# A change to a kernel

A Trainium2 kernel in Tile. Each change is traced through the code before it is run; then its result is given, and at the end why.

## The inputs

From the reference program:

~~~python
D_MODEL = 1024
BATCH = 1
SEQ = 512
DEPTH = 2
HEAD_DIM = 64
EPS = 1e-6
LRU_WIDTH = D_MODEL // 2
LRU_BLOCKS = 8
LRU_BLOCK = LRU_WIDTH // LRU_BLOCKS
LRU_CONV = 4
LRU_C = 8.0
SB_HEADS = 8
SB_WIDTH = SB_HEADS * HEAD_DIM
Q_BLOCK = 128
N_EVEN_SPLITS = 5
SWA_HEADS = D_MODEL // HEAD_DIM
SWA_KV_HEADS = 4
SWA_GROUP = SWA_HEADS // SWA_KV_HEADS
WINDOW = 128
D_FF = 2816
FFN_CONV = 3
N_EVEN = (DEPTH + 1) // 2
N_ODD = DEPTH // 2
kernel_name = "hybrid_rglru_stickbreak_swasink_convffn"
_drawn_inputs = setup_inputs
def setup_inputs(seed: int = 0) -> dict:
    key = jax.random.key(seed)
    ks = iter(jax.random.split(key, 40))
    def nrm(shape, scale):
        return jax.random.normal(next(ks), shape, jnp.float32) * scale
    d = D_MODEL
    u = jax.random.uniform(next(ks), (N_EVEN, LRU_WIDTH), jnp.float32, minval=0.9, maxval=0.999)
    a0 = u ** (1.0 / LRU_C)
    lam = jnp.log(a0) - jnp.log1p(-a0)
    return {
        "x": nrm((BATCH, SEQ, d), 1.0),
        "c": nrm((BATCH, d), 1.0),
        "ada_w": nrm((DEPTH, d, 6 * d), 0.5 * d ** -0.5),
        "ada_b": nrm((DEPTH, 6 * d), 0.02),
        "norm_mix_g": 1.0 + nrm((DEPTH, d), 0.02),
        "norm_ffn_g": 1.0 + nrm((DEPTH, d), 0.02),
        "ev_w_in": nrm((N_EVEN, d, N_EVEN_SPLITS * LRU_WIDTH), d ** -0.5),
        "ev_conv_w": nrm((N_EVEN, LRU_CONV, LRU_WIDTH), LRU_CONV ** -0.5),
        "ev_conv_b": nrm((N_EVEN, LRU_WIDTH), 0.02),
        "ev_wa": nrm((N_EVEN, LRU_BLOCKS, LRU_BLOCK, LRU_BLOCK), LRU_BLOCK ** -0.5),
        "ev_ba": nrm((N_EVEN, LRU_WIDTH), 0.02),
        "ev_wx": nrm((N_EVEN, LRU_BLOCKS, LRU_BLOCK, LRU_BLOCK), LRU_BLOCK ** -0.5),
        "ev_bx": nrm((N_EVEN, LRU_WIDTH), 0.02),
        "ev_lam": lam,
        "ev_qn_g": 1.0 + nrm((N_EVEN, HEAD_DIM), 0.02),
        "ev_kn_g": 1.0 + nrm((N_EVEN, HEAD_DIM), 0.02),
        "ev_w_out": nrm((N_EVEN, LRU_WIDTH + SB_WIDTH, d), (LRU_WIDTH + SB_WIDTH) ** -0.5),
        "od_w_in": nrm((N_ODD, d, (SWA_HEADS + 2 * SWA_KV_HEADS) * HEAD_DIM), d ** -0.5),
        "od_qn_g": 1.0 + nrm((N_ODD, HEAD_DIM), 0.02),
        "od_kn_g": 1.0 + nrm((N_ODD, HEAD_DIM), 0.02),
        "od_sinks": nrm((N_ODD, SWA_HEADS), 1.0),
        "od_w_out": nrm((N_ODD, SWA_HEADS * HEAD_DIM, d), (SWA_HEADS * HEAD_DIM) ** -0.5),
        "ffn_w_gate": nrm((DEPTH, d, D_FF), d ** -0.5),
        "ffn_w_up": nrm((DEPTH, d, D_FF), d ** -0.5),
        "ffn_conv_w": nrm((DEPTH, FFN_CONV, D_FF), FFN_CONV ** -0.5),
        "ffn_conv_b": nrm((DEPTH, D_FF), 0.02),
        "ffn_w_down": nrm((DEPTH, D_FF, d), D_FF ** -0.5),
    }
def setup_inputs(seed=0):
    import zlib
    import numpy as np
    out = dict(_drawn_inputs(seed))
    spreads = {}
    factors = {'norm_mix_g': 8.0,
     'norm_ffn_g': 6.561,
     'ev_conv_b': 3.915,
     'ev_ba': 8.0,
     'ev_bx': 8.0,
     'ev_qn_g': 8.0,
     'ev_kn_g': 8.0,
     'od_qn_g': 8.0,
     'od_kn_g': 8.0,
     'od_sinks': 64.0,
     'ffn_conv_b': 8.0}
    for name, (base, spread) in spreads.items():
        noise = np.random.default_rng([zlib.crc32(name.encode()), seed]).standard_normal(out[name].shape)
        drawn = base * np.exp(spread * noise) if base else spread * noise
        out[name] = __import__('jax').numpy.asarray(drawn.astype(out[name].dtype))
    for name, factor in factors.items():
        out[name] = (out[name] * factor).astype(out[name].dtype)
    return out
~~~

## The kernel

This version passes the check below. Parts that the changes do not touch are left out, as marked.

~~~python
from contextlib import ExitStack
import numpy as np
import concourse.bass as bass
import concourse.tile as tile
from concourse import mybir
from concourse._compat import with_exitstack
F32 = mybir.dt.float32
F32R = mybir.dt.float32r
BF16 = mybir.dt.bfloat16
AF = mybir.ActivationFunctionType
ALU = mybir.AluOpType
P = 128
S = 512
D = 1024
KC = D // P
# ... lines 16 to 24 stand in the diff
_COLS = {}
_n = 0
# ... lines 27 to 34 left out
NCOLS = _n
UNITS = {}
# ... lines 37 to 45 stand in the diff
NUNITS = _u
L0_OUT_STEPS = (5, 6, 8, 9)
L1_Q_STEPS = (1, 3, 5, 7)
L1_OUT_STEPS = (11, 13, 15, 17)
ADA_STEPS = (0, 1, 2, 1, 1)
# ... lines 51 to 57 stand in the diff
    wpool = ctx.enter_context(tc.tile_pool(name="wpool", bufs=4))
    work = ctx.enter_context(tc.tile_pool(name="work", bufs=2))
    pmm = ctx.enter_context(tc.tile_pool(name="pmm", bufs=4, space=bass.MemoryType.PSUM))
    paux = ctx.enter_context(tc.tile_pool(name="paux", bufs=8 - 4, space=bass.MemoryType.PSUM))
    def mm_bank(name):
        return pmm.tile([P, 512], F32, tag="mm", name=name)
    def aux_bank(name):
        return paux.tile([P, 512], F32, tag="aux", name=name)
    def bank(sel, name):
        return aux_bank(name) if sel else mm_bank(name)
    def raw_tile(name):
        return wpool.tile([P, 1024], F32, tag="raw", name=name, bufs=3)
    def pin(i):
        return tc.keep_in_program_order(i)
# ... lines 72 to 77 left out
    hh, hl = h_tiles("h0")
# ... lines 79 to 107 left out
        A.activation(dst, tv, AF.Sqrt, bias=epst)
        V.reciprocal(dst, dst)
    def head_spread(b, d, c):
        e = work.tile([P, NB, P], F32, tag="sq", name=f"e_{c}")
        ev = e.rearrange("p t (i k) -> p t i k", i=2)
        src = d[:, :, c, 0:2].unsqueeze(3).to_broadcast([P, NB, 2, 64])
        A.activation(ev, src, AF.Copy)
        for t in range(NB):
            PE.matmul(b[:, t * P:(t + 1) * P], e[:, t], ident, start=True, stop=True)
    def C(name, i=0, w=1):
# ... lines 118 to 140 stand in the diff
        for i, key in enumerate(keys):
            pending.remove(key)
            spare[key] = prep(key, into=[t[:, i] for t in tiles])
    def prefetch(ahead, pin=lambda i: i):
        while pending and len(ready) < ahead:
            key = pending.pop(0)
            ready[key] = prep(key, None, pin)
    def take(key, ahead=3, pin=lambda i: i):
        if key in spare:
            return spare.pop(key)
        prefetch(1, pin)
        r = ready.pop(key)
# ... lines 153 to 159 stand in the diff
    def copy(on_act, dst, src):
        if on_act:
            A.activation(dst, src, AF.Copy)
        else:
            V.tensor_copy(dst, src)
    def mm3(out, whi, wlo, rhi, rlo, first, last):
        PE.matmul(out, whi, rhi, start=first, stop=False)
        PE.matmul(out, whi, rlo, start=False, stop=False)
        return PE.matmul(out, wlo, rhi, start=False, stop=last)
    ada = const.tile([P, 2, 48], F32, name="ada")
    gs = const.tile([P, 4, KC], F32, name="gs")
    ada_q = [(l, s, m) for l in range(2) for s in (1, 0, 2, 4, 3, 5) for m in range(8)][16:]
    def ada_load(l, s, m):
        t = wpool.tile([P, 1024], F32, tag="adaw", name=f"adaw_{l}_{s}_{m}", bufs=2)
        nc.sync.dma_start(t, adaw[l, s * 8 + m])
        return t
    def ada_col(l, s, m, t):
        return V.tensor_tensor_reduce(
            out=t, in0=t, in1=c_s, scale=1.0, scalar=C(f"ada_b{l}", s * 8 + m),
            op0=ALU.mult, op1=ALU.add, accum_out=ada[:, l, s * 8 + m:s * 8 + m + 1])
    def ada_step(n=1):
        for _ in range(n):
            if ada_q:
                q = ada_q.pop(0)
                t = ada_load(*q)
                with tc.high_priority(offset=-100):
                    pin(ada_col(*q, t))
    def ada_need(l, s):
        while any(q[0] == l and q[1] == s for q in ada_q):
            ada_step()
    def ada_ap(l, s, m, w=1):
        return ada[:, l, s * 8 + m:s * 8 + m + w]
    def make_gs(l, ffn, m=0, w=KC):
# ... lines 193 to 196 left out
    class Norm:
        def __init__(self, l, ffn):
# ... lines 199 to 204 stand in the diff
                return
            s = work.tile([P, S], F32, tag="sq", name=f"sq_{self.tag}_{m}_{sl.start}")
            pin(A.activation(s[:, sl], x[:, m, sl], AF.Square))
            V.tensor_tensor(out=self.acc[:, sl], in0=self.acc[:, sl], in1=s[:, sl], op=ALU.add)
        def rstd(self, sl, parts=None, pin=lambda i: i, b=None):
# ... lines 210 to 219 left out
        def spread(self, pin=lambda i: i):
# ... lines 221 to 224 left out
        def keep(self, b, sl, pin=lambda i: i):
# ... lines 226 to 228 left out
        def chunk(self, m, sl, r=None, pin=lambda i: i, between=lambda: None, then=lambda w: None):
            l, ffn = self.l, self.ffn
            t = work.tile([P, S], F32, tag="ht", name=f"ht_{self.tag}_{m}_{sl.start}")
# ... lines 232 to 234 left out
            sh = ada_ap(l, 3 if ffn else 0, m)
            pin(A.activation(hh[:, m, sl], t[:, sl], AF.Identity, bias=sh))
# ... lines 237 to 242 stand in the diff
                b = self.spread(pin)
                for m in range(KC):
                    self.chunk(m, sl, b)
        def start(self, sl, pin=lambda i: i):
            with tc.high_priority():
                self.rstd(sl, None, pin)
    def preload(func):
        pin(A.activation(dummy, epst, func))
    def proj(bank, w, sl=FULL):
        for k in range(KC):
            ws = slice(k * P, (k + 1) * P)
            mm3(bank[:, sl], w[0][:, ws], w[1][:, ws], hh[:, k, sl], hl[:, k, sl], k == 0, k == KC - 1)
    def add_x(bank, l, s, m, sl):
        V.scalar_tensor_tensor(out=x[:, m, sl], in0=bank[:, sl], scalar=ada_ap(l, s, m), in1=x[:, m, sl],
                               op0=ALU.mult, op1=ALU.add)
# ... lines 258 to 263 stand in the diff
    k2 = [pers.tile([P, 4, S], F32R, name=f"k0_{i}") for i in range(2)]
    kl = [pers.tile([P, 4, S], F32R, name=f"kl0_{i}") for i in range(2)]
# ... lines 266 to 289 left out
    nrm = Norm(0, 0)
# ... lines 291 to 293 left out
        for _ in range(n):
# ... lines 295 to 299 left out
            s = wpool.tile([P, 2, S], F32, tag="whi", name=f"sq0_{m}")
# ... lines 301 to 322 left out
            whi, wlo = (wpool.tile([P, 1024], F32R, tag=n, name=f"{n}_0") for n in ("whi", "wlo"))
            pin(V.tensor_copy(whi, raw))
            return whi, wlo, raw
        whi, wlo, raw = nrm.chunk(0, FULL, rb, pin, first_weights, lambda w:
                                  pin(V.tensor_tensor(out=w[1], in0=w[2], in1=w[0].bitcast(F32), op=ALU.subtract)))
        nrm.keep(rb, FULL, pin)
    def rg_tile(name):
        return pers.tile([P, S], F32, tag="rg", name=name, bufs=8)
    banks = [bank(b >= 4, f"qk{b}") for b in range(8)]
# ... lines 332 to 356 left out
    qlo = keep.tile([P, 4, S], F32R, tag="y0", name="qlo")
    st, done = None, []
    for pair in ((0, 1), (4, 5), (2, 3), (6, 7)):
# ... lines 360 to 362 left out
            s[b] = work.tile([P, S], F32, tag="ht" if b < 4 else "sq", name=f"sqk_{b}", bufs=2)
# ... lines 364 to 374 left out
    for dst, src in ((q2[1][64:128], q2[0][64:128]), (q2[1][0:64], qlo[64:128]), (q2[0][64:128], qlo[0:64])):
        nc.gpsimd.dma_start(dst, src)
    for l in range(2):
        pin(V.scalar_tensor_tensor(out=gg[:, l:l + 1], in0=C(f"qg{l}"), scalar=0.125, in1=C(f"kg{l}"),
                                   op0=ALU.mult, op1=ALU.mult))
    head_columns(rkq, st, 4, "0")
    V.tensor_scalar(out=nrq, in0=rkq, scalar1=-1.0, scalar2=None, op0=ALU.mult)
# ... lines 382 to 384 left out
        kn = work.tile([P, S], F32, tag="ht", name=f"kn_{c}")
        V.scalar_tensor_tensor(out=kn, in0=kraw[c], scalar=gg[:, 0:1], in1=b, op0=ALU.mult, op1=ALU.mult)
        split(k2[0][:, c], kl[0][:, c], kn)
    for k_ in (k2, kl):
        for dst, src in ((k_[1][64:128], k_[0][64:128]), (k_[1][0:64], k_[0][64:128]), (k_[0][64:128], k_[0][0:64])):
# ... lines 390 to 393 left out
    for pair in ((0, 1), (2, 3)):
        r, ig, a, xc, bg, ge = {}, {}, {}, {}, {}, {}
# ... lines 396 to 404 left out
        for c in pair:
            xh, xl = (xcs[:, c % 2, i] for i in range(2))
# ... lines 407 to 414 stand in the diff
                mm3(pb, gwh[:, q * P:(q + 1) * P], gwl[:, q * P:(q + 1) * P], xh, xl, True, True)
# ... lines 416 to 441 left out
    vb = [mm_bank(f"v{t}") for t in range(NB)]
# ... lines 443 to 452 left out
    slots = [wts[0][:, o:o + 1280] for o in (0, 1280, 2560)] + [wts[1][:, 2048 + o:2048 + o + 1280] for o in (0,)]
# ... lines 454 to 507 left out
    def out_m(w, l, m, srch, srcl, sl=FULL, mid=None):
# ... lines 509 to 516 left out
    def out_unit(w, l, u, srch, srcl, sl=FULL, nrm=None):
# ... lines 518 to 521 left out
    def tail(nrm, run, ms, before=lambda: None):
        for m in ms:
            run(m, HALVES[0])
            nrm.square(m, HALVES[0], pin)
        preload(AF.Sqrt)
        before()
        def spread(i):
            pin(i)
            nrm.half(HALVES[0], pin)
        cut = len(ms) // 2
        for m in ms[:cut]:
            last = run(m, HALVES[1])
        pin(last)
        nrm.start(HALVES[0], pin)
        for m in ms[:cut]:
            nrm.square(m, HALVES[1], pin)
        for m in ms[cut:]:
            run(m, HALVES[1], spread if m == ms[-1] else None)
# ... lines 540 to 545 stand in the diff
            out_unit(take(unit(f"l{l}_outB", u)), l, u, srch, srcl, FULL, nrm)
        ws = [take(unit(f"l{l}_outB", u), 1 if u < 3 else 2) for u in (2, 3)]
        tail(nrm, lambda m, sl, mid=None: out_m(ws[m // 2 - 2], l, m, srch, srcl, sl, mid), (4, 5, 6, 7))
        return nrm
    at, ao = 2, 3
# ... lines 551 to 568 left out
    def proj2(pairs, sl):
        for k in range(KC):
# ... lines 571 to 649 stand in the diff
                for s in (1, 2):
                    V.scalar_tensor_tensor(out=t[:, s:], in0=bg[:, :S - s], scalar=C(f"fw{l}", (2 - s) * 22 + f),
                                           in1=t[:, s:], op0=ALU.mult, op1=ALU.add)
                A.activation(t, t, AF.Silu)
                def close():
                    V.scalar_tensor_tensor(out=t, in0=bu, scalar=sign, in1=t, op0=ALU.mult, op1=ALU.mult)
# ... lines 656 to 697 stand in the diff
                        base[0].left += 1
                        base[1].left += 1
                def room(self):
                    n, r = rings[self.tag]
                    return len(r) < n or r[-n].left == 0
# ... lines 703 to 709 stand in the diff
                    if self.t is None and self.base is None:
# ... lines 711 to 726 left out
                def prep(self):
                    if self.w is not None:
                        return
                    self.sum()
                    rings["w"][1].append(Held(self))
                    n = self.width
                    hi, lo = (wpool.tile([P, 1024], F32R, tag=t, name=f"{t}_{self.name}") for t in ("whi", "wlo"))
                    split(hi[:, :n], lo[:, :n], self.t[:, :n])
                    self.w = hi, lo
                    self.left -= 1
            class Held:
                def __init__(self, item):
# ... lines 739 to 761 stand in the diff
                        m = [PE.matmul(out, w[a][:, o:o + P], b[c][:, k], start=slot in "AEF" and k + a + c == 0,
# ... lines 763 to 765 left out
                    if j == 0:
# ... lines 767 to 776 stand in the diff
                        V.tensor_tensor(out=x[:, HI], in0=y[:, LO], in1=s["p5"][:, LO], op=ALU.add)
                    elif slot == "B":
                        V.tensor_tensor(out=y[:, HI], in0=y[:, LO], in1=s["p5"][:, LO], op=ALU.add)
                    elif slot == "C":
                        s["close"] = finish(PAIRS[i] + j, x, y, -1.0)
                    elif slot == "D":
# ... lines 783 to 789 stand in the diff
                    o = slice(k * P, (k + 1) * P)
                    mm3(b, w[0][:, o], w[1][:, o], ah[8 * gi + k], al[8 * gi + k], k == 0, k == 7)
                add_x(b, l, 5, m, FULL)
# ... lines 793 to 798 left out
            def down_rest(w):
                for m in range(4):
                    for k in range(2):
# ... lines 802 to 829 stand in the diff
            order.append((tails[0], lambda w: down_part(1, w), True))
# ... lines 831 to 841 stand in the diff
                        it.load()
                n = 0
                for it, _, _ in order[c:]:
                    if it.plus is not None or it.base is not None:
                        n += 1
                        if n > 4:
                            break
                        if not it.sums:
                            if it.base is None and it.t is None or it.base and not (
# ... lines 851 to 868 stand in the diff
        ada_need(1, 0)
        make_gs(1, 0)
    def kv_start():
        kb = [mm_bank(f"k1_{c}") for c in range(2)]
        vb = [bank(t >= 2, f"v1_{t}") for t in range(NB)]
        kw = [take(unit("l1_k", c), 1, pin) for c in range(2)]
        vw = [take(unit("l1_v", u)) for u in range(2)]
        for sl in HALVES:
# ... lines 877 to 881 left out
            for t in (0, 1) if sl is HALVES[0] else (2, 3):
                ts = slice(t * P, (t + 1) * P)
                for k in range(KC):
                    w, ws = vw[k // 4], slice(k % 4 * 256, (k % 4 + 1) * 256)
                    mm3(vb[t][:, :256], hh[:, k, ts], hl[:, k, ts], w[0][:, ws], w[1][:, ws], k == 0, k == KC - 1)
# ... lines 887 to 895 stand in the diff
    oh, ol = q2
    kh, kl = kept("k1", [P, 4, S])
# ... lines 898 to 902 left out
    s = [work.tile([P, S], F32, tag="sq", name=f"sqk1_{c}", bufs=2) for c in range(2)]
# ... lines 904 to 909 left out
    V.tensor_scalar(out=nsink, in0=C("sinks", 0, 16), scalar1=-1.0, scalar2=None, op0=ALU.mult)
# ... lines 911 to 915 left out
        kn = work.tile([P, S], F32, tag="ht", name=f"kn1_{c}")
        V.scalar_tensor_tensor(out=kn, in0=kraw[:, c], scalar=gg[:, 1:2], in1=b, op0=ALU.mult, op1=ALU.mult)
# ... lines 918 to 938 left out
        ks = slice(256 - nk, 256)
# ... lines 940 to 980 left out
        half, cc = c // 4, c % 4
# ... lines 982 to 985 left out
        s = work.tile([P, S], F32, tag="sq", name=f"sqq1_{c}", bufs=2)
# ... lines 987 to 999 left out
        V.tensor_scalar(out=hs, in0=hs, scalar1=-1.0, scalar2=None, op0=ALU.mult)
# ... lines 1001 to 1005 left out
    for i in range(16 + DO):
# ... lines 1007 to 1014 left out
        if i in L1_OUT_STEPS:
            u = L1_OUT_STEPS.index(i)
            out_unit(take(unit("l1_outA", u)), 1, u, oh[:, 0:4], ol[:, 0:4])
    ada_need(1, 3)
# ... lines 1019 to 1046 stand in the diff
    t = pool.tile([P, 5, 4], F32, name="sp_t")
    m, e, d = (t[:, i] for i in range(3))
    V.tensor_scalar(out=m, in0=lam, scalar1=-1.0, scalar2=0.0, op0=ALU.mult, op1=ALU.max)
    V.tensor_scalar(out=d, in0=lam, scalar1=0.0, scalar2=2.0, op0=ALU.min, op1=ALU.mult)
    V.tensor_tensor(out=d, in0=d, in1=lam, op=ALU.subtract)
# ... lines 1052 to 1054 left out
    V = nc.vector
    m, z, d, z2, s = (t[:, i] for i in range(5))
    V.tensor_scalar(out=d, in0=z, scalar1=2.0, scalar2=None, op0=ALU.add)
    V.reciprocal(d, d)
    V.tensor_tensor(out=z, in0=z, in1=d, op=ALU.mult)
    V.tensor_tensor(out=z2, in0=z, in1=z, op=ALU.mult)
    V.tensor_scalar(out=s, in0=z2, scalar1=1.0 / 17.0, scalar2=None, op0=ALU.mult)
    for k in (15, 13, 11, 9, 7, 5, 3):
        V.scalar_tensor_tensor(out=s, in0=s, scalar=1.0 / k, in1=z2, op0=ALU.add, op1=ALU.mult)
    V.scalar_tensor_tensor(out=s, in0=s, scalar=1.0, in1=z, op0=ALU.add, op1=ALU.mult)
    V.scalar_tensor_tensor(out=s, in0=s, scalar=2.0, in1=m, op0=ALU.mult, op1=ALU.add)
    V.tensor_scalar(out=out[:, 0:4], in0=s, scalar1=8.0, scalar2=None, op0=ALU.mult)
    V.tensor_scalar(out=out[:, 4:8], in0=s, scalar1=-8.0, scalar2=None, op0=ALU.mult)
def _layout(i):
# ... lines 1069 to 1085 left out
    cols = np.concatenate([parts[n] for n in _COLS], axis=1).astype(np.float32)
    xT = np.ascontiguousarray(f["x"][0].T.reshape(KC, P, S).transpose(1, 0, 2))
    adaw = np.ascontiguousarray(f["ada_w"].transpose(0, 2, 1).reshape(2, 48, P, D))
    def mblocks(w):
        k, n = w.shape
        return w.reshape(k // P, P, n // P, P).transpose(2, 1, 0, 3).reshape(n // P, P, k)
# ... lines 1092 to 1099 left out
    gate = np.zeros((4, P, 2, P), np.float32)
# ... lines 1101 to 1104 left out
    u = {
        "l0_qk": kmajor(ev[:, 1024:2048], 1), "l0_v": kmajor(ev[:, 2048:2560], 2),
        "l0_xr": mblocks(ev[:, 0:512]), "l0_gr": mblocks(ev[:, 512:1024]),
# ... lines 1108 to 1144 stand in the diff
    cst[:, 0:128] = np.eye(P)
    cst[0:64, 128 + 32] = 1.0 / 64
    cst[64:128, 128 + 33] = 1.0 / 64
# ... lines 1148 to 1154 stand in the diff
    nc = _bacc.Bacc("TRN2", target_bir_lowering=False, num_devices=1, dynamic_dma_scratch_size=4096)
    arrays, args = {}, []
    for name, a in _layout(inputs).items():
        a = np.ascontiguousarray(a)
        arrays[name] = a
        args.append(nc.dram_tensor(name, a.shape, mybir.dt.from_np(a.dtype), kind="ExternalInput").ap())
    args.append(nc.dram_tensor("outT", (P, KC, S), F32, kind="ExternalOutput").ap())
# ... lines 1162 to 1166 left out
~~~

## The check

Each version is built for the chip and then run in the instruction-level simulator with its race detector on. The run must end, and the outputs must be finite and agree with the reference within bounds. A version can fail by a data race, a semaphore race, a deadlock, NaN or inf, wrong values, a read of memory that it has not written, or a refusal by the build. The simulator fills memory that was never written with NaN and refuses most reads of bytes that still belong to an earlier tile. Tile gives a tile its slot at its first write; tiles of one tag take their slots in the order in which the code first writes them, while other ready work may be reordered; a deadlock over slots is found when the kernel is built.

## Change 1, to the kernel above

~~~diff
--- before.py
+++ after.py
@@ -16,9 +16,9 @@
 NB = S // P
 DFF = 2816
 NFF = DFF // P
-GROUPS = (8, 7, 7)
 PAIRS = tuple(range(2, NFF, 2))
 NST = len(PAIRS)
+NWS = 4 * NST + 3
 DOWN_AFTER = (3, 7)
 EPS = 1e-6
 NEG = -1.0e30
@@ -37,9 +37,9 @@
 _u = 0
 for _name, _w in (
     ("l0_qk", 8), ("l0_v", 4), ("l0_xr", 4), ("l0_gr", 4), ("l0_outA", 4), ("l0_outB", 4),
-    ("g0", 22), ("u0", 22),
+    ("g0", 2), ("u0", 2),
     ("l1_k", 2), ("l1_v", 2), ("l1_q", 8), ("l1_outA", 4), ("l1_outB", 4), ("g1", 2), ("u1", 2),
-    ("d0", 8), ("d1", 16),
+    ("d0", 16), ("d1", 16),
 ):
     UNITS[_name] = _u
     _u += _w
@@ -51,7 +51,7 @@
 FULL = slice(0, S)
 HALVES = (slice(0, S // 2), slice(S // 2, S))
 @with_exitstack
-def trunk(ctx, tc, xT, cvec, cols, adaw, wu, w7, ws, w6, gate, cst, cstb, outT):
+def trunk(ctx, tc, xT, cvec, cols, adaw, wu, ws, w6, gate, cst, cstb, outT):
     nc = tc.nc
     V, A, PE = nc.vector, nc.scalar, nc.tensor
     const = ctx.enter_context(tc.tile_pool(name="const", bufs=1))
@@ -118,23 +118,19 @@
         o, n = _COLS[name]
         assert i + w <= n
         return col[:, o + i:o + i + w]
-    def fetch(key):
-        kind, i = key
-        n = 1024 if kind == "w" else 896
-        raw = raw_tile(f"raw_{kind}{i}")
-        nc.sync.dma_start(raw[:, :n], wu[i] if kind == "w" else w7[i])
+    def fetch(i):
+        raw = raw_tile(f"raw_{i}")
+        nc.sync.dma_start(raw, wu[i])
         return raw
-    def prep(key, raw=None, pin=lambda i: i, into=None):
-        kind, i = key
-        n = 1024 if kind == "w" else 896
-        raw = raw or fetch(key)
+    def prep(i, raw=None, pin=lambda i: i, into=None):
+        raw = raw or fetch(i)
         if into is None:
-            into = [wpool.tile([P, 1024], F32R, tag=t, name=f"{t}_{kind}{i}") for t in ("whi", "wlo")]
+            into = [wpool.tile([P, 1024], F32R, tag=t, name=f"{t}_{i}") for t in ("whi", "wlo")]
         hi, lo = into
-        pin(A.activation(hi[:, :n], raw[:, :n], AF.Copy))
-        pin(V.tensor_tensor(out=lo[:, :n], in0=raw[:, :n], in1=hi[:, :n].bitcast(F32), op=ALU.subtract))
+        pin(A.activation(hi, raw, AF.Copy))
+        pin(V.tensor_tensor(out=lo, in0=raw, in1=hi.bitcast(F32), op=ALU.subtract))
         return hi, lo
-    pending = unit_order()
+    pending = unit_order(0)
     ready = {}
     spare = {}
     def prep_spare(keys, tiles):
@@ -153,7 +149,7 @@
         prefetch(ahead, pin)
         return r
     def unit(name, i=0):
-        return ("w", UNITS[name] + i)
+        return UNITS[name] + i
     def split(dst_hi, dst_lo, src):
         A.activation(dst_hi, src, AF.Copy)
         V.tensor_tensor(out=dst_lo, in0=src, in1=dst_hi.bitcast(F32), op=ALU.subtract)
@@ -199,6 +195,7 @@
             self.l, self.ffn, self.tag = l, ffn, f"{l}_{ffn}"
             self.acc = work.tile([P, S], F32, tag="acc", name=f"acc_{self.tag}", bufs=1)
             self.r = None
+            self.extra = lambda m, sl, t: None
         def square(self, m, sl, pin=lambda i: i):
             if m == 0:
                 A.activation(self.acc[:, sl], x[:, 0, sl], AF.Square)
@@ -237,6 +234,7 @@
             then(w)
             pin(V.scalar_tensor_tensor(out=hl[:, m, sl], in0=t[:, sl], scalar=sh, in1=hh[:, m, sl].bitcast(F32),
                                        op0=ALU.add, op1=ALU.subtract))
+            self.extra(m, sl, t)
             return w
         def half(self, sl, pin=lambda i: i):
             with tc.high_priority():
@@ -258,6 +256,11 @@
     keep = ctx.enter_context(tc.tile_pool(name="keep", bufs=1))
     def kept(name, shape, dtype=F32R):
         return [keep.tile(shape, dtype, tag=f"y{i}", name=f"{name}_{i}") for i in range(2)]
+    fx = ctx.enter_context(tc.tile_pool(name="fx", bufs=1))
+    nsh = const.tile([P, 2, KC], F32, name="nsh")
+    def b_forms(l):
+        V.tensor_scalar(out=nsh[:, l], in0=ada_ap(l, 3, 0, KC), scalar1=-1.0, scalar2=None, op0=ALU.mult)
+        return {n: fx.tile([P, 4, 256], F32, tag=n, name=f"{n}_{l}") for n in ("b11", "n21")}
     lay0 = ExitStack()
     pers = lay0.enter_context(tc.tile_pool(name="l0", bufs=1))
     q2 = [pers.tile([P, 4, S], F32R, name=f"q0_{i}") for i in range(2)]
@@ -407,8 +410,8 @@
             split(xh, xl, xc[c])
             graw = raw_tile(f"graw{c}")
             nc.sync.dma_start(graw[:, :256], gate[c])
-            gwh = pers.tile([P, 256], F32R, tag="gwh", name=f"gwh{c}", bufs=1)
-            gwl = pers.tile([P, 256], F32R, tag="gwl", name=f"gwl{c}", bufs=1)
+            gw = work.tile([P, 2, 256], F32R, tag="sq", name=f"gw{c}")
+            gwh, gwl = gw[:, 0], gw[:, 1]
             split(gwh, gwl, graw[:, :256])
             pr, pi = aux_bank(f"pr{c}"), aux_bank(f"pi{c}")
             for q, pb in ((0, pr), (1, pi)):
@@ -540,6 +543,13 @@
             nrm.square(m, HALVES[1], pin)
     def out_tail(l, srch, srcl, tiles):
         nrm = Norm(l, 1)
+        nrm.forms = b = b_forms(l)
+        def extra(m, sl, t):
+            if m < 4:
+                A.activation(b["b11"][:, m], t[:, sl], AF.Identity, bias=ada_ap(l, 3, m))
+            else:
+                A.activation(b["n21"][:, m - 4], t[:, sl], AF.Identity, bias=nsh[:, l, m:m + 1], scale=-1.0)
+        nrm.extra = extra
         for u in range(2):
             if u == 1:
                 prep_spare([unit(f"{n}{l}", 1) for n in ("g", "u")], tiles)
@@ -571,79 +581,12 @@
             ws = slice(k * P, (k + 1) * P)
             for b, w in pairs:
                 mm3(b[:, sl], w[0][:, ws], w[1][:, ws], hh[:, k, sl], hl[:, k, sl], k == 0, k == KC - 1)
-    def ffn_start(l, nrm, spread_banks=False):
-        banks = []
-        for i in range(2):
-            for n in ("g", "u"):
-                banks.append((bank(spread_banks and n == "u", f"{n}{l}_{i}"), take(unit(f"{n}{l}", i), 2 - len(banks), pin)))
-        for sl in HALVES:
-            if sl is HALVES[1]:
-                nrm.start(sl)
-                nrm.half(sl)
-                prefetch(2)
-            for i in (((0, 1, 2, 3),), ((0, 1), (2, 3)))[sl.start > 0]:
-                proj2([banks[j] for j in i], sl)
-        return [b[0] for b in banks]
-    def ffn(l, early, nxt=None, before=None, after=None):
-        with tc.tile_pool(name=f"ffn{l}", bufs=2) as pool:
-            f = 0
-            for gi, gn in enumerate(GROUPS):
-                acts = []
-                for _ in range(gn):
-                    if f < 2:
-                        bg, bu = early[2 * f:2 * f + 2]
-                    else:
-                        bg, bu = mm_bank(f"g{l}_{f}"), mm_bank(f"u{l}_{f}")
-                        proj(bg, take(unit(f"g{l}", f)))
-                        proj(bu, take(unit(f"u{l}", f)))
-                    t = pool.tile([P, S], F32, tag="gt", name=f"gt{l}_{f}")
-                    A.activation(t, bg, AF.Identity, bias=C(f"fb{l}", f), scale=C(f"fw{l}", 44 + f))
-                    for s in (1, 2):
-                        V.scalar_tensor_tensor(out=t[:, s:], in0=bg[:, :S - s], scalar=C(f"fw{l}", (2 - s) * 22 + f),
-                                               in1=t[:, s:], op0=ALU.mult, op1=ALU.add)
-                    A.activation(t, t, AF.Silu)
-                    V.tensor_tensor(out=t, in0=t, in1=bu, op=ALU.mult)
-                    ah = pool.tile([P, S], F32R, tag="ah", name=f"ah{l}_{f}", bufs=12)
-                    al = pool.tile([P, S], F32R, tag="al", name=f"al{l}_{f}", bufs=12)
-                    split(ah, al, t)
-                    acts.append((ah, al))
-                    f += 1
-                    ada_step(3)
-                ada_need(l, 5)
-                last = gi == len(GROUPS) - 1
-                def down(w, m, sl, mid=None):
-                    b = aux_bank(f"d{l}_{gi}_{m}_{sl.start}")
-                    for k in range(gn):
-                        ws = slice(k * P, (k + 1) * P)
-                        i = mm3(b[:, sl], w[0][:, ws], w[1][:, ws], acts[k][0][:, sl], acts[k][1][:, sl], k == 0, k == gn - 1)
-                        if mid and k == 1:
-                            mid(i)
-                    add_x(b, l, 5, m, sl)
-                    if last and nxt is None:
-                        nc.sync.dma_start(outT[:, m, sl], x[:, m, sl])
-                    return i
-                def key(m):
-                    return unit(f"d{l}", m) if gi == 0 else ("w7", (gi - 1) * 8 + m)
-                if not last or nxt is None:
-                    for m in range(KC):
-                        w = take(key(m))
-                        for sl in HALVES if last and m == KC - 1 else (FULL,):
-                            down(w, m, sl)
-                    continue
-                for m in range(KC - 2):
-                    if m == 4:
-                        prep_spare([unit("l1_v", u) for u in range(2)], kept("spare1", [P, 2, 1024]))
-                    down(take(key(m)), m, FULL)
-                    nxt.square(m, FULL)
-                ws = [take(key(m), 1 if m < KC - 1 else 2) for m in (KC - 2, KC - 1)]
-                tail(nxt, lambda m, sl, mid=None: down(ws[m - KC + 2], m, sl, mid), (KC - 2, KC - 1), before)
-                return after()
-    def ffn_pairs(l, early):
+    def ffn(l, nrm, nxt=None, before=None, after=None):
         LO, HI = HALVES
         with tc.tile_pool(name=f"ffn{l}", bufs=2) as pool:
             G, ah, al = nc.gpsimd, {}, {}
-            def act_tiles(name):
-                return [pool.tile([P, S], F32R, tag=t, name=f"{t}{name}", bufs=10) for t in ("ah", "al")]
+            def act_tiles(name, shape=(P, S), dtype=F32R):
+                return [pool.tile(list(shape), dtype, tag=t, name=f"{t}{name}", bufs=8) for t in ("ah", "al")]
             def finish(f, bg, bu, sign):
                 t = pool.tile([P, S], F32, tag="gt", name=f"gt{l}_{f}")
                 A.activation(t, bg, AF.Identity, bias=C(f"fb{l}", f), scale=C(f"fw{l}", 44 + f))
@@ -656,42 +599,25 @@
                     ah[f], al[f] = act_tiles(f"{l}_{f}")
                     split(ah[f], al[f], t)
                 return close
-            def pair_of(t):
-                return [t[:, i] for i in range(2)]
-            n1 = pair_of(pool.tile([P, 2, 4, 256], F32R, tag="n1", name="n1", bufs=1))
-            n2, t3 = (pair_of(t) for t in kept("forms", [P, 2, 4, 256]))
-            half = [slice(0, 4), slice(4, 8)]
-            b11, b21 = ([h[:, k, LO] for h in (hh, hl)] for k in half)
-            b22 = [h[:, half[1], HI] for h in (hh, hl)]
-            t4 = [h[:, half[0], HI] for h in (hh, hl)]
-            def whole(name, k, sl):
-                r = []
-                for i in range(2):
-                    t = pool.tile([P, 2, 256], F32, tag=("ah", "al")[i], name=f"{name}_{i}", bufs=10)
-                    ks = slice(4 * k + 2 * i, 4 * k + 2 * i + 2)
-                    G.tensor_tensor(out=t, in0=hh[:, ks, sl].bitcast(F32), in1=hl[:, ks, sl].bitcast(F32), op=ALU.add)
-                    r.append(t)
-                return r
-            def form(dst, out, a, b, neg):
-                for i in range(2):
-                    if neg:
-                        V.scalar_tensor_tensor(out=out[i], in0=a[i], scalar=-1.0, in1=b[i], op0=ALU.mult, op1=ALU.subtract)
-                    else:
-                        V.tensor_tensor(out=out[i], in0=a[i], in1=b[i], op=ALU.subtract)
-                    ks = slice(2 * i, 2 * i + 2)
-                    split(dst[0][:, ks], dst[1][:, ks], out[i])
-            r11, r12 = whole("r11", 0, LO), whole("r12", 0, HI)
-            form(n1, r11, r11, r12, False)
-            r22, r21 = whole("r22", 1, HI), whole("r21", 1, LO)
-            form(n2, r11, r11, r22, True)
-            form(t3, r12, r22, r12, False)
-            form(t4, r11, r11, r21, True)
-            for f in range(2):
-                finish(f, early[2 * f], early[2 * f + 1], 1.0)()
-            rings = {"raw": (3, []), "sw": (4, []), "adaw": (2, []), "w": (4, [])}
+            early = [bank(n == "u", f"{n}{l}_{i}") for i in range(2) for n in ("g", "u")]
+            units = [unit(f"{n}{l}", i) for i in range(2) for n in ("g", "u")]
+            pairs = [(b, take(u, 2 - j, pin)) for j, (b, u) in enumerate(zip(early, units))]
+            proj2(pairs, LO)
+            b11, n21 = (nrm.forms[n] for n in ("b11", "n21"))
+            n12, b22 = act_tiles(f"n12_{l}", (P, 2, 256), F32), act_tiles(f"b22_{l}", (P, 2, 256), F32)
+            def extra(m, sl, t):
+                if m < 4:
+                    A.activation(n12[m // 2][:, m % 2], t[:, sl], AF.Identity, bias=nsh[:, l, m:m + 1], scale=-1.0)
+                else:
+                    A.activation(b22[m // 2 - 2][:, m % 2], t[:, sl], AF.Identity, bias=ada_ap(l, 3, m))
+            nrm.extra = extra
+            nrm.start(HI)
+            nrm.half(HI)
+            rings = {"raw": (3, []), "sw": (6, []), "adaw": (2, []), "w": (4, [])}
             class Item:
-                def __init__(self, name, src, tag, width=1024, plus=None, base=None):
+                def __init__(self, name, src, tag, width=1024, plus=None, base=None, ada=None):
                     self.name, self.src, self.tag, self.width, self.plus, self.base = name, src, tag, width, plus, base
+                    self.ada = ada
                     self.left = 1
                     self.t = self.sums = self.w = None
                     if base is not None:
@@ -703,7 +629,7 @@
                 def tile(self):
                     assert self.room(), self.name
                     rings[self.tag][1].append(self)
-                    bufs = {"raw": 3, "sw": 4, "adaw": 2}[self.tag]
+                    bufs = rings[self.tag][0]
                     p = pool if self.tag == "sw" else wpool
                     self.t = p.tile([P, 1024], F32, tag=self.tag, name=f"r_{self.name}", bufs=bufs)
                 def load(self):
@@ -739,23 +665,52 @@
                     item.held, self.left = self, 1
             blocks = []
             for i in range(NST):
-                b = [ws[4 * i + j] for j in range(4)]
-                a11, a12 = Item(f"a11_{i}", b[0], "raw"), Item(f"a12_{i}", b[1], "raw")
-                a22 = Item(f"a22_{i}", b[3], "sw")
-                s1, s3 = Item(f"s1_{i}", b[2], "sw", plus=b[3]), Item(f"s3_{i}", b[2], "sw", plus=b[0])
-                s2 = Item(f"s2_{i}", None, "adaw", base=(s1, a11))
-                s4 = Item(f"s4_{i}", None, "adaw", base=(s2, a12))
+                b = [ws[l * NWS + 4 * i + j] for j in range(4)]
+                a11, a12 = Item(f"a11_{l}_{i}", b[0], "raw"), Item(f"a12_{l}_{i}", b[1], "raw")
+                a22 = Item(f"a22_{l}_{i}", b[3], "sw")
+                s1, s3 = Item(f"s1_{l}_{i}", b[2], "sw", plus=b[3]), Item(f"s3_{l}_{i}", b[2], "sw", plus=b[0])
+                s2 = Item(f"s2_{l}_{i}", None, "adaw", base=(s1, a11))
+                s4 = Item(f"s4_{l}_{i}", None, "adaw", base=(s2, a12))
                 blocks.append({"A": a11, "B": s3, "C": s4, "D": a22, "E": a12, "F": s1, "G": s2})
-            forms = {"A": b11, "B": t3, "C": b22, "D": t4, "E": b21, "F": n1, "G": n2}
+            def pair_of(t):
+                return [t[:, i] for i in range(2)]
+            n1 = pair_of(pool.tile([P, 2, 4, 256], F32R, tag="n1", name=f"n1_{l}", bufs=1))
+            n2, t3 = (pair_of(t) for t in kept(f"forms{l}", [P, 2, 4, 256]))
+            ks = [slice(0, 4), slice(4, 8)]
+            p11, p21, p22, t4 = ([h[:, ks[k], sl] for h in (hh, hl)] for k, sl in ((0, LO), (1, LO), (1, HI), (0, HI)))
+            forms = {"A": p11, "B": t3, "C": p22, "D": t4, "E": p21, "F": n1, "G": n2}
+            def add_to(a, b):
+                for i in range(2):
+                    G.dma_start(a[i], b[i], accum_op=ALU.add)
+            def split_form(dst, src, neg=False):
+                for i in range(2):
+                    hi, lo = (d[:, 2 * i:2 * i + 2] for d in dst)
+                    A.activation(hi, src[i], AF.Copy, scale=-1.0 if neg else 1.0)
+                    if neg:
+                        V.scalar_tensor_tensor(out=lo, in0=src[i], scalar=-1.0, in1=hi.bitcast(F32), op0=ALU.mult, op1=ALU.subtract)
+                    else:
+                        V.tensor_tensor(out=lo, in0=src[i], in1=hi.bitcast(F32), op=ALU.subtract)
+            def twos(t):
+                return [t[:, 2 * i:2 * i + 2] for i in range(2)]
+            def make_forms():
+                b, n = twos(b11), twos(n21)
+                add_to(b, n12)
+                split_form(n1, b)
+                add_to(b, b22)
+                split_form(n2, b, True)
+                add_to(b22, n12)
+                add_to(b, n)
+                split_form(t3, b22)
+                split_form(t4, b)
             st = [{} for _ in range(NST)]
             def product(i, slot):
                 w, b = blocks[i][slot].w, forms[slot]
                 for j in range(2):
                     s = st[i].setdefault(j, {})
                     if slot == "A":
-                        s["y"] = aux_bank(f"y{i}_{j}")
+                        s["y"] = aux_bank(f"y{l}_{i}_{j}")
                     if slot == "E":
-                        s["x"] = mm_bank(f"x{i}_{j}")
+                        s["x"] = mm_bank(f"x{l}_{i}_{j}")
                     out = s["x"][:, HI] if slot in "CF" else s["x"][:, LO] if slot == "E" else s["y"][:, LO]
                     for k in range(4):
                         o = j * 512 + k * P
@@ -767,10 +722,10 @@
                         head = first
                     x, y = s.get("x"), s["y"]
                     if slot == "A":
-                        s["p1"] = work.tile([P, S], F32, tag="sq", name=f"p1_{i}_{j}")
+                        s["p1"] = work.tile([P, S], F32, tag="sq", name=f"p1_{l}_{i}_{j}")
                         A.activation(s["p1"][:, LO], y[:, LO], AF.Copy)
                     elif slot == "F":
-                        s["p5"] = work.tile([P, S], F32, tag="ht", name=f"p5_{i}_{j}")
+                        s["p5"] = work.tile([P, S], F32, tag="ht", name=f"p5_{l}_{i}_{j}")
                         A.activation(s["p5"][:, LO], x[:, HI], AF.Copy)
                         V.tensor_tensor(out=x[:, LO], in0=x[:, LO], in1=s["p1"][:, LO], op=ALU.add)
                     elif slot == "G":
@@ -783,7 +738,10 @@
                         s["close"]()
             def out_x(b, m, sl):
                 add_x(b, l, 5, m, sl)
-                nc.sync.dma_start(outT[:, m, sl], x[:, m, sl])
+                if nxt is None:
+                    nc.sync.dma_start(outT[:, m, sl], x[:, m, sl])
+                elif sl is FULL:
+                    nxt.square(m, sl)
             def down(gi, m, w):
                 b = mm_bank(f"d{l}_{gi}_{m}")
                 for k in range(8):
@@ -802,28 +760,39 @@
                         o = slice(m * 256 + k * P, m * 256 + (k + 1) * P)
                         mm3(part[m], w[0][:, o], w[1][:, o], ah[20 + k], al[20 + k], False, k == 1)
                     out_x(part[m], m, FULL)
-            def down_last(m, w):
-                b = bank(m % 2, f"d{l}_2_{m}")
-                for sl in HALVES if m == KC - 1 else (FULL,):
+            def down_last(m, w, sls, mid=None):
+                for sl in sls:
+                    b = bank(m % 2, f"d{l}_2_{m}_{sl.start}")
                     for k in range(6):
                         o = slice(k * P, (k + 1) * P)
-                        mm3(b[:, sl], w[0][:, o], w[1][:, o], ah[16 + k][:, sl], al[16 + k][:, sl], k == 0, k == 5)
+                        i = mm3(b[:, sl], w[0][:, o], w[1][:, o], ah[16 + k][:, sl], al[16 + k][:, sl], k == 0, k == 5)
+                        if mid and k == 1:
+                            mid(i)
                     out_x(b, m, sl)
+                return i
             order = []
             def slot(i, n):
                 order.append((blocks[i][n], lambda w: product(i, n), True))
-            tails = [Item(f"dt{i}", ws[4 * NST + i], "raw") for i in range(3)]
+            def ada_item():
+                if ada_q:
+                    q = ada_q.pop(0)
+                    order.append((Item("ada_%d_%d_%d" % q, adaw[q[0], q[1] * 8 + q[2]], "sw", ada=q), None, True))
+            tails = [Item(f"dt{l}_{i}", ws[l * NWS + 4 * NST + i], "raw") for i in range(3)]
             for i in range(NST):
                 slot(i, "A")
                 if i:
                     for n in "BCD":
                         slot(i - 1, n)
+                if l == 0 and i > 1:
+                    ada_item()
                 for n in "EFG":
                     slot(i, n)
                 if i in DOWN_AFTER:
                     gi = DOWN_AFTER.index(i)
                     for m in range(KC):
-                        order.append((Item(f"d{gi}_{m}", wu[UNITS["d1"] + 8 * gi + m], "raw"),
+                        ada_item()
+                        ada_item()
+                        order.append((Item(f"d{l}_{gi}_{m}", wu[UNITS[f"d{l}"] + 8 * gi + m], "raw"),
                                       lambda w, gi=gi, m=m: down(gi, m, w), True))
             order.append((tails[0], lambda w: down_part(0, w), False))
             slot(NST - 1, "B")
@@ -831,11 +800,15 @@
             slot(NST - 1, "C")
             slot(NST - 1, "D")
             order.append((tails[1], lambda w: (down_part(2, w), down_part(3, w)), True))
+            ada_item()
+            ada_item()
             order.append((tails[2], down_rest, True))
-            for m in range(4, KC):
-                order.append((Item(f"d2_{m}", w6[m - 4], "raw", 768), lambda w, m=m: down_last(m, w), True))
+            last = [Item(f"d{l}_2_{m}", w6[l * 4 + m - 4], "raw", 768) for m in range(4, KC)]
+            for m in range(4, KC if nxt is None else KC - 2):
+                sls = HALVES if m == KC - 1 else (FULL,)
+                order.append((last[m - 4], lambda w, m=m, sls=sls: down_last(m, w, sls), True))
             def upkeep(c):
-                for it, _, _ in order[c:c + 9]:
+                for it, _, _ in order[c:c + 12]:
                     if it.t is None and it.base is None:
                         if not it.room():
                             break
@@ -851,18 +824,43 @@
                                     it.room() and all(b.t is not None for b in it.base)):
                                 continue
                             it.sum()
-                for it, _, _ in order[c:c + 4]:
-                    r = rings["w"][1]
-                    if it.w is None:
-                        if len(r) >= 4 and r[-4].left or it.t is None and not it.room():
+                n = 0
+                for it, _, _ in order[c:]:
+                    if it.ada is None:
+                        n += 1
+                        if n > 4:
                             break
-                        it.prep()
-            for c, (it, run, last) in enumerate(order):
+                        r = rings["w"][1]
+                        if it.w is None:
+                            if len(r) >= 4 and r[-4].left or it.t is None and not it.room():
+                                break
+                            it.prep()
+            upkeep(0)
+            make_forms()
+            for i in ((0, 1), (2, 3)):
+                proj2([pairs[j] for j in i], HI)
+            for f in range(2):
+                finish(f, early[2 * f], early[2 * f + 1], 1.0)()
+            for c, (it, run, done) in enumerate(order):
                 upkeep(c)
+                if it.ada is not None:
+                    with tc.high_priority(offset=-100):
+                        pin(ada_col(*it.ada, it.t))
+                    it.left = 0
+                    continue
                 it.prep()
                 run(it.w)
-                if last:
+                if done:
                     it.held.left = 0
+            if nxt is None:
+                return None
+            pending.extend(unit_order(1))
+            prep_spare([unit("l1_v", u) for u in range(2)], kept("spare1", [P, 2, 1024]))
+            for it in last[2:]:
+                it.prep()
+            prefetch(1)
+            tail(nxt, lambda m, sl, mid=None: down_last(m, last[m - 4].w, (sl,), mid), (KC - 2, KC - 1), before)
+            return after()
     nrm1 = Norm(1, 0)
     def before_l1():
         ada_need(1, 1)
@@ -887,9 +885,8 @@
         return kb, vb
     hh, hl = h_tiles("h1")
     nrm = out_tail(0, *q2, kept("spare0", [P, 2, 1024]))
-    early = ffn_start(0, nrm)
     lay0.close()
-    kb, vb = ffn(0, early, nrm1, before_l1, kv_start)
+    kb, vb = ffn(0, nrm, nrm1, before_l1, kv_start)
     lay1 = ExitStack()
     pl = lay1.enter_context(tc.tile_pool(name="l1", bufs=1))
     q2 = [pl.tile([P, KC, S], F32R, name=f"q1_{i}") for i in range(2)]
@@ -1019,28 +1016,22 @@
     ada_need(1, 4)
     make_gs(1, 1)
     nrm = out_tail(1, oh[:, 4:8], ol[:, 4:8], kept("spare2", [P, 2, 1024]))
-    early = ffn_start(1, nrm, True)
     lay1.close()
-    ffn_pairs(1, early)
-def unit_order():
+    ffn(1, nrm)
+def unit_order(l):
     def w(name, idx):
-        return [("w", UNITS[name] + i) for i in idx]
-    def ffn(l):
-        o, f = [], 0
-        for gi, gn in enumerate(GROUPS):
-            for _ in range(gn):
-                o += w(f"g{l}", (f,)) + w(f"u{l}", (f,))
-                f += 1
-            o += w("d0", range(8)) if gi == 0 else [("w7", (gi - 1) * 8 + m) for m in range(8)]
-        return o
-    order = w("l0_qk", range(8))
-    for pair in ((0, 1), (2, 3)):
-        order += w("l0_xr", pair) + w("l0_gr", pair)
-    order += w("l0_v", range(4)) + w("l0_outA", range(4)) + w("l0_outB", range(4)) + ffn(0)
-    order += w("l1_k", range(2)) + w("l1_v", range(2)) + w("l1_q", range(8))
-    order += w("l1_outA", range(4)) + w("l1_outB", range(4))
+        return [UNITS[name] + i for i in idx]
+    order = []
+    if l == 0:
+        order += w("l0_qk", range(8))
+        for pair in ((0, 1), (2, 3)):
+            order += w("l0_xr", pair) + w("l0_gr", pair)
+        order += w("l0_v", range(4)) + w("l0_outA", range(4)) + w("l0_outB", range(4))
+    else:
+        order += w("l1_k", range(2)) + w("l1_v", range(2)) + w("l1_q", range(8))
+        order += w("l1_outA", range(4)) + w("l1_outB", range(4))
     for i in range(2):
-        order += w("g1", (i,)) + w("u1", (i,))
+        order += w(f"g{l}", (i,)) + w(f"u{l}", (i,))
     return order
 def softplus_exp(nc, pool, lam):
     V, A = nc.vector, nc.scalar
@@ -1108,37 +1099,26 @@
         "l0_outA": pairs(f["ev_w_out"][0][0:512]), "l0_outB": pairs(f["ev_w_out"][0][512:1024]),
         "l1_k": mblocks(od[:, 1024:1280]), "l1_v": kmajor(od[:, 1280:1536], 4), "l1_q": mblocks(od[:, 0:1024]),
     }
-    w7, ws, w6 = [], [], []
+    ws, w6 = [], []
     rows = f["od_w_out"][0].reshape(2, 2, 4, 64, D).transpose(0, 2, 1, 3, 4).reshape(D, D)
     u["l1_outA"], u["l1_outB"] = pairs(rows[0:512]), pairs(rows[512:1024])
     for l in range(2):
         g, up = mblocks(f["ffn_w_gate"][l]), mblocks(f["ffn_w_up"][l])
         wd = f["ffn_w_down"][l]
-        if l == 1:
-            u["g1"], u["u1"] = g[:2], up[:2]
-            for i in PAIRS:
-                for m in (g, up):
-                    b = m[i:i + 2].reshape(2, P, 2, 512).transpose(2, 1, 0, 3).reshape(2, P, 1024)
-                    ws += [b[0:1], b[1:2]]
-            u["d1"] = np.concatenate([mblocks(wd[:8 * P]), mblocks(wd[8 * P:16 * P])])
-            b = mblocks(wd[16 * P:])
-            for m in (0, 2):
-                ws.append(np.concatenate([b[m, :, :512], b[m + 1, :, :512]], axis=1)[None])
-            ws.append(np.concatenate([b[m, :, 512:] for m in range(4)], axis=1)[None])
-            w6 = b[4:]
-            continue
-        u["g0"], u["u0"] = g, up
-        o = 0
-        for gi, gn in enumerate(GROUPS):
-            b = mblocks(wd[o * P:(o + gn) * P])
-            o += gn
-            if gi == 0:
-                u[f"d{l}"] = b
-            else:
-                w7.append(b)
+        u[f"g{l}"], u[f"u{l}"] = g[:2], up[:2]
+        for i in PAIRS:
+            for m in (g, up):
+                b = m[i:i + 2].reshape(2, P, 2, 512).transpose(2, 1, 0, 3).reshape(2, P, 1024)
+                ws += [b[0:1], b[1:2]]
+        u[f"d{l}"] = np.concatenate([mblocks(wd[:8 * P]), mblocks(wd[8 * P:16 * P])])
+        b = mblocks(wd[16 * P:])
+        for m in (0, 2):
+            ws.append(np.concatenate([b[m, :, :512], b[m + 1, :, :512]], axis=1)[None])
+        ws.append(np.concatenate([b[m, :, 512:] for m in range(4)], axis=1)[None])
+        w6.append(b[4:])
     wu = np.concatenate([u[n] for n in UNITS], axis=0)
     assert wu.shape == (NUNITS, P, 1024)
-    w7, ws = np.concatenate(w7, axis=0), np.concatenate(ws, axis=0)
+    ws, w6 = np.concatenate(ws, axis=0), np.concatenate(w6, axis=0)
     import ml_dtypes
     i_ = np.arange(P)
     cst = np.zeros((P, 450), np.float32)
@@ -1148,7 +1128,7 @@
     cst[:, 194:322] = np.where(i_[None, :] > i_[:, None], 0.0, NEG)
     cst[:, 322:450] = np.where(i_[None, :] <= i_[:, None], 0.0, NEG)
     cstb = np.concatenate([np.eye(P), np.where(i_[None, :] < i_[:, None], 0.0, NEG)], axis=1).astype(ml_dtypes.bfloat16)
-    return {"xT": xT, "cvec": f["c"].reshape(1, D), "cols": cols, "adaw": adaw, "wu": wu, "w7": w7, "ws": ws, "w6": w6, "gate": gate.reshape(4, P, 256), "cst": cst, "cstb": cstb}
+    return {"xT": xT, "cvec": f["c"].reshape(1, D), "cols": cols, "adaw": adaw, "wu": wu, "ws": ws, "w6": w6, "gate": gate.reshape(4, P, 256), "cst": cst, "cstb": cstb}
 def kernel(**inputs):
     import concourse.bacc as _bacc
     from concourse.bass_utils import run_bass_kernel_spmd as _run
~~~

### Trace

1. The hunks in order.
 - Constants: `GROUPS` goes, `NWS = 4 * NST + 3` = 43 comes; units g0/u0 shrink to 2, d0 grows to 16; the `w7` argument goes.
 - `fetch`/`prep`: keys become plain integers, width always 1024.
 - `Norm`: an `extra` hook per chunk. `fx` pool with tags b11, n21 ([P,4,256] F32); `nsh` const.
 - Gate weights: `gw` in tag "sq" of `work`.
 - `out_tail`: `b_forms(l)` and an `extra` for half LO.
 - `ffn_start` and the old `ffn` go; `ffn_pairs` becomes `ffn` for both layers. "ah"/"al" bufs 10 to 8, "sw" ring 4 to 6; forms are built with accumulating DMAs from GpSimd.
 - `order` gains ada items; `down_last` takes slices; the end of `ffn` gains a layer 0 tail.
 - Main program: `lay0.close()` and `lay1.close()` now precede all early projections. `unit_order(l)` and the host layout follow.

2. Host indices. PAIRS = 2,4,...,20, so NST = 10 and each layer appends 40 blocks plus 3 tails = 43 = NWS. `ws[l * NWS + 4 * i + j]` and `w6[l * 4 + m - 4]` fit. `u["d0"]` has 16 blocks against ("d0", 16). These agree.

3. `gw`: [P,2,256] F32R is 2048 bytes, the size of the "sq" tile [P,512] F32. It is written by `split(gwh, gwl, ...)` and read by `mm3` in the same trip; it closes.

4. `nsh`: `b_forms(l)` reads `ada_ap(l, 3, 0, KC)` at the start of `out_tail`. For layer 1 `ada_need(1, 3)` is printed earlier. For layer 0 the steps that fill it lie in omitted lines, so no finding is drawn.

5. Which weights do the early projections hold? `out_tail` runs `prep_spare([unit(f"{n}{l}", 1) for n in ("g", "u")], tiles)`, with tiles from `kept("spare0", [P, 2, 1024])`. `kept` gives tags `y0` and `y1` in `keep`, a pool of bufs=1. In `ffn`, `units` is g0, u0, g1, u1; the first two come from the whi/wlo ring, and the last two pop out of `spare`. So `pairs[2]` and `pairs[3]` read the spare0 tiles: y0 holds the high parts, y1 the low parts.

6. Who reads spare0 last? `proj2(pairs, LO)` runs at the top of `ffn`. The HI half runs much later:
 `upkeep(0)`, `make_forms()`, then `for i in ((0, 1), (2, 3)): proj2([pairs[j] for j in i], HI)`. The trip (2, 3) reads spare0 after `make_forms()` in program order. In the old code `ffn_start` finished both halves before any form was made.

7. What does `make_forms` write? `n2, t3 = (pair_of(t) for t in kept(f"forms{l}", [P, 2, 4, 256]))`: n2 takes tag y0, t3 tag y1, each the next tile after spare0 in a one-slot tag. The first write of n2 is the `A.activation(hi, src[i], AF.Copy, ...)` inside `split_form(n2, b, True)`. It needs the y0 slot, so spare0's y0 tile must have been released, and a release depends on all of that tile's accessors, the HI matmuls of pairs 2 and 3 included. Thus: n2 write waits for proj2 (2, 3) on HI.

8. Do those matmuls wait for `make_forms`? `proj2` reads `hh[:, k, sl], hl[:, k, sl]` for k = 0..7, sl = HI. Among the forms, `t4` is `[h[:, ks[k], sl] for h in (hh, hl)]` with k = 0, sl = HI, that is hh[:, 0:4, 256:512] and the same of hl. `split_form(t4, b)` writes exactly those bytes, and stands before the HI projections. By Tile's dependency tracking the matmuls for k = 0..3 depend on that write. Trip i=0 writes chunks 0 and 1, trip i=1 chunks 2 and 3.

9. Does the t4 write depend on n2? The order in `make_forms` is: `add_to(b, n12)`, `split_form(n1, b)`, `add_to(b, b22)`, `split_form(n2, b, True)`, `add_to(b22, n12)`, `add_to(b, n)`, `split_form(t3, b22)`, `split_form(t4, b)`. The `add_to(b, n)` DMA overwrites b in place, so it must wait until `split_form(n2, b, True)` has read b. `split_form(t4, b)` reads the result of that DMA, so it follows.

10. The circle: n2's first write needs slot y0; y0 frees after proj2 (2, 3) HI; that needs hh[:, 0:4, HI] as t4; t4 needs b after `add_to(b, n)`; that needs n2 written from the old b. Can reordering of ready work break it? None of the four links is a queue order; each is a slot or data dependency, so no schedule escapes. Layer 0 meets it first, since `out_tail(0, ..., kept("spare0", ...))` and `ffn(0, ...)` have the same form, and layer 1 with spare2 repeats it.

11. Is the ring of converted weights another such circle? `upkeep(0)` preps up to four Items into whi/wlo, whose slots are partly held by `pairs[0]` and `pairs[1]` until their HI projection. Those preps wait for it, but `make_forms` reads none of their results, and other ready ScalarE work may pass them. It adds delay only.

12. Suppose the slots were no obstacle: would the values be right? The matmuls of step 8 would read T4, a sum of blocks, in place of normalised chunks 0..3 of the second half. Gate and up of blocks 0 and 1 would then be wrong for positions 256..511. That is a second fault, finite and later.

13. The remaining places. `add_to` is an accumulating F32 SBUF to SBUF copy issued from GpSimd; the Trainium skill's DMA page ties accumulation during a DMA to SWDGE, which GpSimd is, and its warning about an accumulate beside another access of the same bytes is met by Tile's waits between the chained adds. n12 and b22 take two ah and two al slots of 8 each; blocks 0 and 1 take two more. Slots there suffice at the start. `G.dma_start` does not touch PSUM.

14. Weighing: the slot circle through y0 is certain on every schedule and is met when the build schedules the kernel, before any value exists. The misplaced `make_forms()` also spoils values, but those never get computed. Forecast: the build should find a deadlock over the y0 slot.

Verdict before the run: it deadlocks (chance of passing: 3 in 100).

### Result

The version deadlocked.

~~~text
DeadlockException: Deadlock detected!
Tile forms0_0_2322 (needed by I-2366, InstActivation from kernel.py::688) is waiting for a slot of tag 'y0' of pool 'keep' (bufs=1); all of that tag's slots are held by spare0_0_1882.
Tile r_s1_0_2_2703 (needed by I-2704, InstDMACopy from kernel.py::638) is waiting for a slot of tag 'sw' of pool 'ffn0' (bufs=6); all of that tag's slots are held by r_a22_0_0_2334, r_a22_0_1_2600, r_ada_0_5_3_2633, r_s1_0_1_2500, r_s3_0_0_2332, r_s3_0_1_2534.
Tile r_s4_0_1_2744 (needed by I-2745, InstTensorTensor from kernel.py::650) is waiting for a slot of tag 'adaw' of pool 'wpool' (bufs=2); all of that tag's slots are held by r_s2_0_1_2635, r_s4_0_0_2340.
Tile whi_s3_0_0_2566 (needed by I-2568, InstActivation from kernel.py::154) is waiting for a slot of tag 'whi' of pool 'wpool' (bufs=4); all of that tag's slots are held by whi_28_1936, whi_30_1976, whi_a11_0_1_2536, whi_s2_0_0_2354.
Tile y0_1_0_2641 (needed by I-2642, InstMatmult from kernel.py::717) is waiting for a slot of tag 'aux' of pool 'paux' (bufs=4); all of that tag's slots are held by u0_0_2170, u0_1_2172, y0_0_0_2504, y0_0_1_2519.
Tile forms0_1_2323 (needed by I-2374, InstActivation from kernel.py::688) is waiting for a slot of tag 'y1' of pool 'keep' (bufs=1); all of that tag's slots are held by spare0_1_1883.
Tile r_a11_0_3_2784 (needed by I-2785, InstDMACopy from kernel.py::638) is waiting for a slot of tag 'raw' of pool 'wpool' (bufs=3); all of that tag's slots are held by r_a11_0_2_2502, r_a12_0_1_2498, r_a12_0_2_2671.
If the tiles on a line above must be live at the same time, raise bufs= for their tag or give some of them another tag.
  line 1142, in kernel: with tile.TileContext(nc) as tc:
~~~

## Trying a fix

Steps 7 to 10 found this circle: forms0_0 (I-2366) waits for `y0`, held by spare0_0; forms0_1 (I-2374) likewise for `y1`, held by spare0_1. Placing `make_forms()` after both HI `proj2` calls removes it and the overwrite of step 12, in both layers.

~~~diff
--- before.py
+++ after.py
@@ -837,7 +837,7 @@
                             it.prep()
             upkeep(0)
-            make_forms()
             for i in ((0, 1), (2, 3)):
                 proj2([pairs[j] for j in i], HI)
+            make_forms()
             for f in range(2):
                 finish(f, early[2 * f], early[2 * f + 1], 1.0)()
~~~

The HI matmuls now read the normalised chunks and depend on no form, so spare0 and the first two converted weights are released, and the forms can follow. The sums match the old forms block by block. `upkeep(0)` still converts four weights early, two of which only wait for those releases. No tile is added. The risk lies in what the deadlock hid: the layer 0 tail, the `ada` order through the "sw" ring, and the accumulating DMAs. Chance of passing: 82 in 100.

The patched version passed the check.

The pass, which was not on a chip, confirms that running both HI projections before `make_forms()` breaks the circle in both layers. The patch cures the fault; it gives up only the earlier printed place of the form work, `n1` included. The forecast's "two of which only wait for those releases" is false: in the failing run `whi_s2_0_0` held a slot while `whi_28` and `whi_30` were still held. The wait of `forms0_1` for `y1` follows from the circle and is no link in it: `t4` reads nothing of `t3`, so that wait would end once the HI matmuls had run.

## Why change 1 failed

A tile in a one-slot tag can be written only when every reader of the tile before it is done, and no reordering helps when one of those readers needs data that can be made only after the new tile is written. Here `t4` is not computed from `n2`: `add_to(b, n)` overwrites `b`, so it must wait until the write of `n2` has read the old `b`. That release rule is Tile's; the message shows only the holder and the waiter. Before the change only layer 1 made forms, and there `ffn_start` had issued both halves before them, so the old weights had no reader left that could wait for a form.

On a chip. The build stops while the instructions are being ordered, so no program exists and nothing reaches a chip.

The trace in hindsight. The trace's forecast was right, and for the reported cause: steps 5 to 10 trace the `y0` circle. Step 11 is false where it says of the preps in `upkeep(0)` that "Those preps wait for it", meaning the HI projection: in the message `whi_s2_0_0`, one of those four items, and even the later `whi_a11_0_1` hold slots while the early weights are held. The recounts (43 blocks per layer, 2048 bytes, chunks 0 to 3) hold. Step 12's second fault is real in the printed order but was never reached; the patched version removes it too, since its HI `proj2` calls come first. Step 4 left its doubt open on omitted lines, and the pass of the patched version shows no fault there.

To carry over. When a change moves a read of a tile past other code, check whether that code takes the tile's single slot for a new tile, and whether the moved read depends on data that can be produced only after that new tile is written, be it computed from the tile or stored over something that the tile's write must read first.
